# A change to a kernel

A Trainium2 kernel in Tile. Each change is traced through the code before it is run; then its result is given, and at the end why.

## The inputs

From the reference program:

~~~python
D_MODEL = 1024
BATCH = 1
SEQ = 256
DEPTH = 2
N_EVEN = (DEPTH + 1) // 2
N_ODD = DEPTH // 2
N_SUB = 3
D_FF = 2816
EPS = 1e-6
POOL_WINDOWS = (2, 4, 8, 16)
POOL_GROUPS = len(POOL_WINDOWS)
POOL_WIDTH = D_MODEL // 2
POOL_GROUP_DIM = POOL_WIDTH // POOL_GROUPS
DIFF_HEADS = 4
DIFF_HEAD_DIM = 64
DIFF_V_DIM = 2 * DIFF_HEAD_DIM
DIFF_QK_WIDTH = DIFF_HEADS * 2 * DIFF_HEAD_DIM
DIFF_WIDTH = DIFF_HEADS * DIFF_V_DIM
Q_BLOCK = 128
EVEN_IN = POOL_WIDTH + 2 * DIFF_QK_WIDTH + DIFF_WIDTH
EVEN_MIX = POOL_WIDTH + DIFF_WIDTH
MLSTM_HEADS = 4
MLSTM_QK_DIM = 128
MLSTM_V_DIM = 256
MLSTM_CHUNK = 128
MLSTM_QK_WIDTH = MLSTM_HEADS * MLSTM_QK_DIM
MLSTM_V_WIDTH = MLSTM_HEADS * MLSTM_V_DIM
ODD_IN = 2 * MLSTM_QK_WIDTH + 2 * MLSTM_V_WIDTH + 2 * MLSTM_HEADS
ODD_MIX = MLSTM_V_WIDTH
kernel_name = "hybrid_pool_diffattn_mlstm_macaron_adaln"
~~~

The reference program's inputs, by name, type and shape:

~~~text
x: float32 [1, 256, 1024]
c: float32 [1, 1024]
w_mod: float32 [2, 1024, 9216]
b_mod: float32 [2, 9216]
norm_g: float32 [2, 3, 1024]
w_ffn_gate: float32 [2, 2, 1024, 2816]
w_ffn_up: float32 [2, 2, 1024, 2816]
w_ffn_down: float32 [2, 2, 2816, 1024]
w_in_even: float32 [1, 1024, 2048]
w_pool: float32 [1, 4, 128, 128]
pool_scale: float32 [1, 512]
diff_lambda: float32 [1, 4, 64]
diff_subln_g: float32 [1, 128]
w_out_even: float32 [1, 1024, 1024]
w_in_odd: float32 [1, 1024, 3080]
b_gates_odd: float32 [1, 2, 4]
mlstm_norm_g: float32 [1, 1024]
w_out_odd: float32 [1, 1024, 1024]
final_g: float32 [1024]
~~~

## The kernel

This version passes the check below. Parts that the changes do not touch are left out, as marked.

~~~python
from contextlib import ExitStack
import concourse.bass as bass
import concourse.tile as tile
from concourse import mybir
from concourse.masks import make_identity
from concourse._compat import with_exitstack
F32 = mybir.dt.float32
F32R = mybir.dt.float32r
AF = mybir.ActivationFunctionType
ALU = mybir.AluOpType
AX = mybir.AxisListType
P = 128
D = 1024
T = 256
KT = D // P
FF = 2816
NF = FF // P
DEPTH = 2
NSUB = 3
EPS = 1e-6
NEG = -1.0e30
CHUNK_UNITS = 16
HALF_UNITS = 8
WINDOWS = (2, 4, 8, 16)
LAMBDA_INIT = 0.2
NH = 4
XC = T + 2
def _blocks(text):
    return [(v[0], int(v[1])) for v in text.split()]
EVEN_IN_ORDER = _blocks("q0 k0 v0 q1 k1 v1 q2 k2 v2 q3 k3 v3 u3 u2 u1 u0")
EVEN_OFF = {"u": 0, "q": 4, "k": 8, "v": 12}
EVEN_OUT_K = (4, 5, 6, 3, 2, 7, 1, 0)
ODD_IN_ORDER = _blocks("k0 q0 v0 v1 k1 q1 v2 v3 k2 q2 v4 v5 k3 q3 v6 v7 o0 o1 o2 o3 o4 o5 o6 o7")
ODD_OFF = {"q": 0, "k": 4, "v": 8, "o": 16}
NSTART = 8
START_BLOCKS = [(f, i) for f in range(NSTART) for i in range(2)]
PACK, PACK2 = {}, {}
def _lay(d, items):
    o = 0
    for n, w in items:
        d[n] = (o, o + w)
        o += w
    return o
NPACK = _lay(PACK, (("norm_g", 48), ("final_g", 8), ("b_mod", 144), ("pool_scale", 4), ("subln_g", 1),
                    ("mlstm_g", 8), ("b_gates", 1)))
NPACK2 = _lay(PACK2, (("w_gates", 64), ("w_pool", 512), ("lam", 256)))
def sweep(blocks, ks, group=2, late=1):
    blocks, ks = list(blocks), list(ks)
    for b in blocks[:group]:
        for k in ks[:-late]:
            yield b, k
    for k in ks[-late:]:
        for b in blocks[:group]:
            yield b, k
    for b in blocks[group:]:
        for k in ks:
            yield b, k
def ffn_blocks():
    return [(f, i) for f in range(NF) for i in range(2)]
def ffn_sweep(first):
    if not first:
        yield from sweep(ffn_blocks(), range(KT))
        return
    for k in range(KT):
        for b in START_BLOCKS:
            yield b, k
    for b in ffn_blocks()[len(START_BLOCKS):]:
        for k in range(KT):
            yield b, k
# ... lines 70 to 84 left out
def mod_order():
    out = []
    for g in range(0, DEPTH * NSUB * 3, 3):
        norm = [(g + w) * KT + k for k in range(KT) for w in range(2)]
        out += norm
        if g:
            out[-2 * KT:-2 * KT] = [(g - 1) * KT + k for k in range(KT)]
    return out + [(DEPTH * NSUB * 3 - 1) * KT + k for k in range(KT)]
MOD_POINTS = ((8, 8), (41, 32), (72, 44), (104, 56), (124, 68), (145, 72))
def mod_schedule(nchunks):
    out = []
    for j in range(nchunks):
        v = 8.0 if j <= MOD_POINTS[0][0] else 72.0
        for (a, va), (b, vb) in zip(MOD_POINTS, MOD_POINTS[1:]):
            if a < j <= b:
                v = va + (vb - va) * (j - a) / (b - a)
        out.append(int(v + 1e-9))
    return out
@with_exitstack
def trunk_kernel(ctx: ExitStack, tc: tile.TileContext, xT, crow, pack, pack2, wst, mst, outT):
    nc = tc.nc
    nchunks = wst.shape[0]
    const = ctx.enter_context(tc.tile_pool(name="const", bufs=1))
    raw_pool = ctx.enter_context(tc.tile_pool(name="raw", bufs=5))
    wh_pool = ctx.enter_context(tc.tile_pool(name="wh", bufs=4))
    wl_pool = ctx.enter_context(tc.tile_pool(name="wl", bufs=4))
    hid = ctx.enter_context(tc.tile_pool(name="hid", bufs=46))
    tmp = ctx.enter_context(tc.tile_pool(name="tmp", bufs=2))
    small = ctx.enter_context(tc.tile_pool(name="small", bufs=2))
    ps_one = ctx.enter_context(tc.tile_pool(name="ps_one", bufs=8, space=bass.MemoryType.PSUM))
    uid = [0]
    def nm(s):
        uid[0] += 1
        return f"{s}_{uid[0]}"
    def one():
        return ps_one.tile([P, 512], F32, tag="one", name=nm("one"))
    def slot(dt=F32):
        return hid.tile([P, XC], dt, tag="hid", name=nm("hid"))
    def scol(n, w=1, bufs=None):
        kw = {} if bufs is None else {"bufs": bufs}
        return small.tile([P, w], F32, tag=n, name=nm(n), **kw)
    pk = const.tile([P, NPACK], F32, name="pk")
    pk2 = const.tile([P, NPACK2], F32, name="pk2")
    cact = const.tile([P, D], F32, name="cact")
    xa = const.tile([P, KT, T], F32, name="xa")
    x = [xa[:, k, :] for k in range(KT)]
    xh = [const.tile([P, XC], F32R, name=f"xh{k}") for k in range(KT)]
    xl = [const.tile([P, XC], F32R, name=f"xl{k}") for k in range(KT)]
    rext = const.tile([P, XC], F32, name="rext")
    ident = const.tile([P, P], F32, name="ident")
    ones = const.tile([P, P], F32, name="ones")
    mhalf = const.tile([P, 2], F32, name="mhalf")
    modc = [const.tile([P, KT], F32, name=f"mod{g}") for g in range(DEPTH * NSUB * 3)]
    masks3 = const.tile([P, 3 * P], F32R, name="masks3")
    identr = const.tile([P, P], F32R, name="identr")
    maskT = const.tile([P, P], F32, name="maskT")
    tri = const.tile([P, P], F32, name="tri")
    band = const.tile([P, len(WINDOWS), 3 * P], F32, name="band")
    wgh = const.tile([P, 64], F32R, name="wgh")
    wgl = const.tile([P, 64], F32R, name="wgl")
    def pcol(n, i=0, w=1):
        if n in PACK:
            return pk[:, PACK[n][0] + i:PACK[n][0] + i + w]
        return pk2[:, PACK2[n][0] + i:PACK2[n][0] + i + w]
    cr = raw_pool.tile([P, 2048], F32, tag="raw", name="cr")[0:1, 0:D]
# ... lines 150 to 155 left out
        ps = one()
        nc.tensor.matmul(ps, lhsT=ones[0:1, :], rhs=cr[:, i * 512:(i + 1) * 512], start=True, stop=True)
# ... lines 158 to 161 left out
    def constants():
        m3 = tmp.tile([P, 2, 3 * P], F32, tag="sc", name="m3")[:, 0, :]
        nc.gpsimd.memset(m3, 0.0)
        for i in (0, 2):
            nc.gpsimd.affine_select(out=m3[:, i * P:(i + 1) * P], in_=m3[:, i * P:(i + 1) * P], pattern=[[-1, P]],
                                    compare_op=ALU.is_ge, fill=NEG, base=0, channel_multiplier=1)
        nc.vector.tensor_copy(masks3, m3)
        nc.vector.tensor_copy(identr, ident)
        nc.gpsimd.memset(maskT, 0.0)
        nc.gpsimd.affine_select(out=maskT, in_=maskT, pattern=[[1, P]], compare_op=ALU.is_ge,
                                fill=NEG, base=0, channel_multiplier=-1)
        nc.gpsimd.memset(tri, 1.0)
        nc.gpsimd.affine_select(out=tri, in_=tri, pattern=[[1, P]], compare_op=ALU.is_ge,
                                fill=0.0, base=0, channel_multiplier=-1)
        for g, w in enumerate(WINDOWS):
            nc.gpsimd.memset(band[:, g, :], 1.0 / w)
            for t in range(w - 1):
                nc.gpsimd.memset(band[:, g, t:t + 1], 1.0 / (t + 1))
            for lo, n in ((0, T), (T, P)):
                m = band[:, g, lo:lo + n]
                nc.gpsimd.affine_select(out=m, in_=m, pattern=[[1, n]], compare_op=ALU.is_ge, fill=0.0,
                                        base=0, channel_multiplier=-1)
                nc.gpsimd.affine_select(out=m, in_=m, pattern=[[-1, n]], compare_op=ALU.is_ge, fill=0.0,
                                        base=w - 1, channel_multiplier=1)
                nc.gpsimd.tensor_tensor(out=m[:, 0:P], in0=m[:, 0:P], in1=ident, op=ALU.subtract)
        nc.sync.dma_start(pk2, pack2)
        nc.vector.tensor_copy(wgh, pcol("w_gates", 0, 64))
        nc.vector.tensor_tensor(out=wgl, in0=pcol("w_gates", 0, 64), in1=wgh.bitcast(F32), op=ALU.subtract)
# ... lines 190 to 193 left out
    def mod_chunk(parts=1):
        m = mod_done[0]
        mod_done[0] += 1
        r = raw_pool.tile([P, 2048], F32, tag="raw", name=nm("rawm"))
        w = 2048 // parts
        for i in range(parts):
            nc.sync.dma_start(r[:, i * w:(i + 1) * w], mst[m][:, i * w:(i + 1) * w])
        mod_wait.append((m, r))
    def mod_sums(keep):
        while len(mod_wait) > keep:
            m, r = mod_wait.pop(0)
            for i in range(2):
                n = mods[2 * m + i]
                ri = r[:, i * D:(i + 1) * D]
                nc.vector.tensor_tensor_reduce(
                    out=ri, in0=ri, in1=cact, scale=1.0, scalar=0.0,
                    op0=ALU.mult, op1=ALU.add, accum_out=modc[n // KT][:, n % KT:n % KT + 1])
                mod_ready[n] = True
# ... lines 212 to 215 left out
    def load_half(i):
        c, sl = i // 2, slice((i % 2) * 1024, (i % 2 + 1) * 1024)
        if i % 2 == 0:
            raws[c] = raw_pool.tile([P, 2048], F32, tag="raw", name=nm("raww"))
            loaded[0] = c + 1
        nc.sync.dma_start(raws[c][:, sl], wst[c][:, sl])
    def split_to(h):
        while split_done[0] <= min(h, 2 * nchunks - 1):
            i = split_done[0]
            split_done[0] += 1
            c = i // 2
            if loaded[0] <= c:
                while mod_done[0] < mod_sched[c]:
                    mod_chunk()
                raws[c] = raw_pool.tile([P, 2048], F32, tag="raw", name=nm("raww"))
                nc.sync.dma_start(raws[c], wst[c])
                loaded[0] = c + 1
            src = raws[c][:, (i % 2) * 1024:(i % 2 + 1) * 1024]
            whs[i] = wh_pool.tile([P, 1024], F32R, tag="wh", name=nm("wh"))
            wls[i] = wl_pool.tile([P, 1024], F32R, tag="wl", name=nm("wl"))
            nc.scalar.activation(whs[i], src, AF.Copy)
            ins = nc.vector.tensor_tensor(out=wls[i], in0=src, in1=whs[i].bitcast(F32), op=ALU.subtract)
            if i % 2 == 1:
                with tc.issue_after(ins.ins):
                    mod_sums(0)
    lanes = []
    def step(lane):
        try:
            lane[1] = unit_next[0] + next(lane[0])
        except StopIteration:
            lanes.remove(lane)
    def spawn(gen):
        lanes.append([gen, unit_next[0]])
        step(lanes[-1])
    def tick():
        for lane in list(lanes):
            if lane in lanes and lane[1] <= unit_next[0]:
                step(lane)
    def run_until(cond):
        while not cond():
            assert lanes
            for lane in list(lanes):
                if lane in lanes:
                    step(lane)
    def unit():
        u = unit_next[0]
        h = u // HALF_UNITS
        split_to(h + look[0])
        tick()
        unit_next[0] += 1
        sl = slice((u % HALF_UNITS) * P, (u % HALF_UNITS + 1) * P)
        return whs[h][:, sl], wls[h][:, sl]
    def mm3(out, r, start, stop, skip=False):
        wh, wl = unit()
        rh, rl = r
        nc.tensor.matmul(out, lhsT=wh, rhs=rh, start=start, stop=False, skip_group_check=skip)
        nc.tensor.matmul(out, lhsT=wl, rhs=rh, start=False, stop=False, skip_group_check=skip)
        nc.tensor.matmul(out, lhsT=wh, rhs=rl, start=False, stop=stop, skip_group_check=skip)
    def gemm(order, ks, rhs, out, done):
        ks = list(ks)
        for b, k in order:
            mm3(out(b), rhs(k), k == ks[0], k == ks[-1])
            if k == ks[-1]:
                done(b)
    A_cols, B_cols, G_cols = {}, {}, {}
    def mod_cols(l, s, k0, k1):
        g0 = (l * NSUB + s) * 3
        if (l, s) not in A_cols:
            A_cols[(l, s)], B_cols[(l, s)] = scol("acol", KT), scol("bcol", KT)
        a, b, sc = A_cols[(l, s)], B_cols[(l, s)], scol("sc", KT)
        while not all((g0 + w) * KT + k in mod_ready for w in range(2) for k in range(k0, k1)):
            mod_sums(len(mod_wait) - 1)
        sl = slice(k0, k1)
        w = k1 - k0
        nc.vector.tensor_tensor(out=b[:, sl], in0=modc[g0][:, sl], in1=pcol("b_mod", g0 * KT + k0, w), op=ALU.add)
        nc.vector.tensor_tensor(out=sc[:, sl], in0=modc[g0 + 1][:, sl], in1=pcol("b_mod", (g0 + 1) * KT + k0, w),
                                op=ALU.add)
        nc.vector.scalar_tensor_tensor(out=a[:, sl], in0=sc[:, sl], scalar=1.0,
                                       in1=pcol("norm_g", (l * NSUB + s) * KT + k0, w), op0=ALU.add, op1=ALU.mult)
    def gate_cols(l, s):
        g0 = (l * NSUB + s) * 3 + 2
        g = scol("gcol", KT)
        while not all(g0 * KT + k in mod_ready for k in range(KT)):
            mod_sums(len(mod_wait) - 1)
        nc.vector.tensor_tensor(out=g, in0=modc[g0], in1=pcol("b_mod", g0 * KT, KT), op=ALU.add)
        if s != 1:
            nc.vector.tensor_scalar(out=g, in0=g, scalar1=0.5, scalar2=None, op0=ALU.mult)
        G_cols[(l, s)] = g
    stat = {}
    def square(k, eng, alone=False):
        if k == 0:
            stat["acc"], stat["sq"] = tmp.tile([P, T], F32, tag="acc", name=nm("acc")), None
            nc.scalar.activation(stat["acc"], x[k], AF.Square)
            return
        sq = tmp.tile([P, T], F32, tag="sq", name=nm("sq"))
        nc.scalar.activation(sq, x[k], AF.Square)
        if alone:
            stat["sq"] = sq
        else:
            eng.tensor_tensor(out=stat["acc"], in0=stat["acc"], in1=sq, op=ALU.add)
    def prep_x(k, key):
        ak = A_cols[key][:, k:k + 1]
        bk = B_cols[key][:, k:k + 1].broadcast_to([P, 2])
        nc.scalar.activation(xh[k][:, 0:T], x[k], AF.Copy, scale=ak)
        nc.vector.scalar_tensor_tensor(out=xl[k][:, 0:T], in0=x[k], scalar=ak, in1=xh[k][:, 0:T].bitcast(F32),
                                       op0=ALU.mult, op1=ALU.subtract)
        nc.vector.tensor_copy(xh[k][:, T:XC], bk)
        nc.vector.tensor_tensor(out=xl[k][:, T:XC], in0=bk, in1=xh[k][:, T:XC].bitcast(F32), op=ALU.subtract)
    def rstd_cols(ss, n, width, tag):
        v = scol(tag + "v", width)
        nc.vector.tensor_scalar(out=v, in0=ss, scalar1=1.0 / n, scalar2=EPS, op0=ALU.mult, op1=ALU.add)
        r = scol(tag + "r", width)
        nc.gpsimd.tensor_tensor(out=r, in0=v, in1=mhalf[:, 0:width], op=ALU.pow)
        return r
    def stats_sum():
        ps = one()
        for i in range(2):
            sl = slice(i * P, (i + 1) * P)
            parts = [v for v in (stat["acc"], stat["sq"]) if v is not None]
            for j, v in enumerate(parts):
                nc.tensor.matmul(ps[:, i:i + 1], lhsT=v[:, sl], rhs=ones[:, 0:1], start=j == 0,
                                 stop=j == len(parts) - 1)
        r = rstd_cols(ps[:, 0:2], D, 2, "n")
        stat["rcol"] = r
    def stats_bcast():
        ps = one()
        for i in range(2):
            nc.tensor.matmul(ps[:, i * P:(i + 1) * P], lhsT=stat["rcol"][:, i:i + 1].broadcast_to([P, P]), rhs=ident,
                             start=True, stop=True)
        return ps[:, 0:T]
    ready = {"stats": False, "wait": []}
    def stats_lane(wait, then=None):
        yield wait
        stats_sum()
        yield 7
        ps = stats_bcast()
        nc.scalar.activation(rext[:, 0:T], ps, AF.Copy)
        ready["stats"] = True
        for f in ready["wait"]:
            f()
        ready["wait"] = []
        if then is not None:
            then()
    def after_stats(f):
        if ready["stats"]:
            f()
        else:
            ready["wait"].append(f)
    def residual(l, s, n, ps, nxt):
        nc.vector.scalar_tensor_tensor(out=x[n], in0=ps, scalar=G_cols[(l, s)][:, n:n + 1], in1=x[n],
                                       op0=ALU.mult, op1=ALU.add)
        if nxt is not None:
            prep_x(n, nxt)
            square(n, nc.gpsimd)
        else:
            square(n, nc.gpsimd, n == KT - 1)
            nc.scalar.activation(fin[:, n, :], x[n], AF.Copy, scale=pcol("final_g", n))
    def to_x(l, s, order, ks, rhs, nxt):
        outs = {}
        def out(n):
            if n not in outs:
                outs[n] = one()
            return outs[n][:, 0:T]
        def done(n):
            if n == 0:
                gate_cols(l, s)
            if nxt is not None:
                mod_cols(*nxt, n, n + 1)
            residual(l, s, n, outs.pop(n)[:, 0:T], nxt)
        gemm(order, ks, rhs, out, done)
    def swiglu(f, hs, gate, bias_g, up, bias_u):
        sg = tmp.tile([P, T], F32, tag="sg", name=nm("sg"))
        nc.scalar.activation(sg, gate, AF.Silu, bias=bias_g)
        h = tmp.tile([P, T], F32, tag="h", name=nm("h"))
        nc.vector.scalar_tensor_tensor(out=h, in0=up, scalar=bias_u, in1=sg, op0=ALU.add, op1=ALU.mult)
        hh, hl = slot(F32R), slot(F32R)
        nc.scalar.activation(hh[:, 0:T], h, AF.Copy)
        nc.gpsimd.tensor_tensor(out=hl[:, 0:T], in0=h, in1=hh[:, 0:T].bitcast(F32), op=ALU.subtract)
        hs[f] = (hh[:, 0:T], hl[:, 0:T])
    def ffn(l, s, nxt):
        hs, ts = {}, {}
        def done(b):
            f, i = b
            if i == 0:
                return
            def evac():
                t = tmp.tile([P, 2, XC], F32, tag="t", name=nm("t"))
                for i in range(2):
                    nc.vector.tensor_tensor(out=t[:, i, :], in0=ts.pop((f, i))[:, 0:XC], in1=rext, op=ALU.mult)
                swiglu(f, hs, t[:, 0, 0:T], t[:, 0, T:T + 1], t[:, 1, 0:T], t[:, 1, T:T + 1])
            after_stats(evac)
        def out(b):
            if b not in ts:
                ts[b] = one()
            return ts[b][:, 0:XC]
        ready["stats"] = False
        spawn(stats_lane(15))
        gemm(ffn_sweep(False), range(KT), lambda k: (xh[k], xl[k]), out, done)
        to_x(l, s, sweep(range(KT), range(NF)), range(NF), lambda f: hs[f], nxt)
    def first_ffn(nxt):
        hs, ts, xn = {}, {}, []
        mod_chunk(2)
        nc.sync.dma_start(pk, pack)
        for i in range(2):
            load_half(i)
        for k in range(KT):
            square(k, nc.vector)
        mod_sums(0)
        stats_sum()
        nc.scalar.activation(rext[:, 0:T], stats_bcast(), AF.Copy)
        for k in range(KT):
            xn.append(slot()[:, 0:T])
            eng = nc.vector if k == 0 else nc.gpsimd
            eng.tensor_tensor(out=xn[k], in0=x[k], in1=rext[:, 0:T], op=ALU.mult)
        def bank(f):
            if f not in ts:
                ts[f] = one()
            return ts[f]
        def out(b):
            f, i = b
            return bank(f)[:, i * T:(i + 1) * T]
        def done(b):
            f, i = b
            if i == 1:
                t = ts.pop(f)
                swiglu(f, hs, t[:, 0:T], 0.0, t[:, T:2 * T], 0.0)
        order = list(ffn_sweep(True))
        nb = len(START_BLOCKS)
        nh = 2
        look[0] = 0
        for k in range(KT):
            if k:
                mod_chunk()
                mod_sums(0)
            while nh * HALF_UNITS < (k + 1) * nb:
                load_half(nh)
                nh += 1
            mod_cols(0, 0, k, k + 1)
            a, b = (v[(0, 0)][:, k:k + 1] for v in (A_cols, B_cols))
            nc.scalar.activation(xh[k][:, 0:T], xn[k], AF.Identity, bias=b, scale=a)
            nc.scalar.activation(xn[k], xn[k], AF.Identity, bias=b, scale=a)
            nc.vector.tensor_tensor(out=xl[k][:, 0:T], in0=xn[k], in1=xh[k][:, 0:T].bitcast(F32), op=ALU.subtract)
            split_to(((k + 1) * nb - 1) // HALF_UNITS)
            for b, _ in order[k * nb:(k + 1) * nb]:
                mm3(out(b), (xh[k][:, 0:T], xl[k][:, 0:T]), k == 0 and b[1] == 0, k == KT - 1, True)
                if k == KT - 1:
                    done(b)
        look[0] = 2
        constants()
        gemm(order[KT * nb:], range(KT), lambda k: (xh[k][:, 0:T], xl[k][:, 0:T]), out, done)
        to_x(0, 0, sweep(range(KT), range(NF)), range(NF), lambda f: hs[f], nxt)
    def split_y(src, col):
        yh, yl = slot(F32R), slot(F32R)
        nc.scalar.activation(yh[:, 0:T], src, AF.Copy, scale=col)
        nc.vector.scalar_tensor_tensor(out=yl[:, 0:T], in0=src, scalar=col, in1=yh[:, 0:T].bitcast(F32),
                                       op0=ALU.mult, op1=ALU.subtract)
        return yh[:, 0:T], yl[:, 0:T]
    def in_proj(blocks, then, done):
        outs = {}
        def out(b):
            if b not in outs:
                outs[b] = one()
            return outs[b][:, 0:XC]
        def evac(b):
            t = tmp.tile([P, XC], F32, tag="ti", name=nm("ti"))
            nc.vector.tensor_tensor(out=t, in0=outs.pop(b)[:, 0:XC], in1=rext, op=ALU.mult)
            done(b, t[:, 0:T], t[:, T:T + 1])
        ready["stats"] = False
        spawn(stats_lane(15, then))
        gemm(sweep(blocks, range(KT)), range(KT), lambda k: (xh[k], xl[k]), out,
             lambda b: after_stats(lambda: evac(b)))
    def keep(src, bias):
        p = slot()
        nc.scalar.activation(p[:, 0:T], src, AF.Identity, bias=bias)
        return p
    def even_mixer(l, nxt):
        lamc = scol("lamc", 4)
        gc = scol("gc")
        parts, vT, ys = {}, {}, {}
        def scalars():
            for i in range(2):
                la = pcol("lam", 128 * i, 64)
                nc.vector.tensor_tensor_reduce(
                    out=la, in0=la, in1=pcol("lam", 128 * i + 64, 64), scale=1.0, scalar=0.0,
                    op0=ALU.mult, op1=ALU.add, accum_out=lamc[:, i:i + 1])
            nc.scalar.activation(lamc[:, 0:2], lamc[:, 0:2], AF.Exp)
            nc.vector.tensor_tensor(out=lamc[:, 2:3], in0=lamc[:, 1:2], in1=lamc[:, 0:1], op=ALU.subtract)
            nc.vector.tensor_scalar(out=lamc[:, 3:4], in0=lamc[:, 2:3], scalar1=LAMBDA_INIT, scalar2=None,
                                    op0=ALU.subtract)
            nc.vector.tensor_scalar(out=gc, in0=pcol("subln_g"), scalar1=1.0 - LAMBDA_INIT, scalar2=None,
                                    op0=ALU.mult)
        def head(h):
# ... lines 508 to 518 left out
            sc = tmp.tile([P, 2, 3 * P], F32, tag="sc", name=nm("sc"))
            cols = (slice(0, P), slice(P, 3 * P))
            mx, nb, sm, r = (small.tile([P, 2, 2], F32, tag=n, name=nm(n)) for n in ("mx", "nb", "sm", "rs"))
# ... lines 522 to 525 left out
            for i in range(2):
                for c in range(2):
                    nc.scalar.activation(sc[:, c, cols[i]], pp[c][:, cols[i]], AF.Exp, bias=nb[:, i, c:c + 1],
                                         scale=0.125, accum_out=sm[:, i, c:c + 1])
            nc.vector.reciprocal(r, sm)
            r1 = scol("r1", 2)
            nc.vector.tensor_scalar(out=r1, in0=r[:, :, 1], scalar1=lamc[:, 3:4], scalar2=None, op0=ALU.mult)
            for i in range(2):
                nc.scalar.activation(sc[:, 0, cols[i]], sc[:, 0, cols[i]], AF.Copy, scale=r[:, i, 0:1])
                nc.vector.scalar_tensor_tensor(out=sc[:, 0, cols[i]], in0=sc[:, 1, cols[i]], scalar=r1[:, i:i + 1],
                                               in1=sc[:, 0, cols[i]], op0=ALU.mult, op1=ALU.add)
            yield 28
            pt = one()
            for j in range(3):
                nc.tensor.transpose(out=pt[:, j * P:(j + 1) * P], in_=sc[:, 0, j * P:(j + 1) * P], identity=ident)
            aT = tmp.tile([P, 3 * P], F32, tag="aT", name=nm("aT"), bufs=4)
            nc.scalar.activation(aT, pt[:, 0:3 * P], AF.Copy)
            yield 12
            while h not in vT:
                yield 1
            po = one()
            nc.tensor.matmul(po[:, 0:P], lhsT=aT[:, 0:P], rhs=vT[h][:, 0:P], start=True, stop=True)
            nc.tensor.matmul(po[:, P:T], lhsT=aT[:, P:2 * P], rhs=vT[h][:, 0:P], start=True, stop=False)
            nc.tensor.matmul(po[:, P:T], lhsT=aT[:, 2 * P:3 * P], rhs=vT[h][:, P:T], start=False, stop=True)
            ss = scol("ss", 2)
            oq = slot()
            for i in range(2):
                sl = slice(i * P, (i + 1) * P)
# ... lines 554 to 560 left out
            for i in range(2):
                sl = slice(i * P, (i + 1) * P)
                nc.tensor.transpose(out=py[:, sl], in_=oq[:, sl], identity=ident)
            ys[4 + h] = split_y(py[:, 0:T], gc)
        def turn_v(i):
            yield 12
            p = parts.pop(("v", i))
            pt = one()
            for j in range(2):
                nc.tensor.transpose(out=pt[:, j * P:(j + 1) * P], in_=p[:, j * P:(j + 1) * P], identity=ident)
            v = slot()
            nc.scalar.activation(v[:, 0:T], pt[:, 0:T], AF.Copy)
            yield 9
            vT[i] = v
        def pool_group(g, src, bias):
            u = keep(src, bias)
            yield 16
            pz = one()
            for i in range(2):
                sl = slice(i * P, (i + 1) * P)
                nc.tensor.matmul(pz[:, sl], lhsT=u[:, sl], rhs=pcol("w_pool", g * P, P), start=True, stop=True)
            z = slot()
            nc.scalar.activation(z[:, 0:T], pz[:, 0:T], AF.Copy)
            yield 18
            ps = one()
            nc.tensor.matmul(ps[:, 0:P], lhsT=z[:, 0:P], rhs=band[:, g, 0:P], start=True, stop=True)
            nc.tensor.matmul(ps[:, P:T], lhsT=z[:, 0:P], rhs=band[:, g, P:T], start=True, stop=False)
            nc.tensor.matmul(ps[:, P:T], lhsT=z[:, P:T], rhs=band[:, g, T:3 * P], start=False, stop=True)
            ys[g] = split_y(ps[:, 0:T], pcol("pool_scale", g))
        def done(blk, src, bias):
            kind, i = blk
            if kind == "u":
                spawn(pool_group(i, src, bias))
                return
            parts[blk] = keep(src, bias)
            if kind == "v":
                spawn(turn_v(i))
            if kind == "k":
                spawn(head(i))
        def rhs(k):
            run_until(lambda: k in ys)
            return ys[k]
        in_proj(EVEN_IN_ORDER, scalars, done)
        to_x(l, 1, sweep(range(KT), EVEN_OUT_K, 3, 2), EVEN_OUT_K, rhs, nxt)
    def odd_mixer(l, nxt):
        st = {"ready": False, "dw": {}, "qw": {}}
        QS = 128.0 ** -0.5
        parts, ST, kTw, qp, hnT, ys = {}, {}, {}, {}, {}, {}
        hg = scol("hg", 8)
        def new(n):
            return small.tile([P, 2, 4], F32, tag=n, name=nm(n))
        def gates():
            yield 1
            pg = one()
            for k in range(KT):
                sl = slice(8 * k, 8 * k + 8)
# ... lines 617 to 621 left out
            gb = small.tile([8, 1], F32, tag="gb", name=nm("gb"))
# ... lines 623 to 630 left out
            g = small.tile([P, 2, 8], F32, tag="gt", name=nm("gt"))
# ... lines 632 to 654 left out
            rw = small.tile([4, 512], F32, tag="rw", name=nm("rw"), bufs=1)
            nc.vector.tensor_copy(rw, pr[0:4, :])
            mr = small.tile([4, T], F32, tag="mr", name=nm("mr"), bufs=1)
            mp = small.tile([4, 1], F32, tag="mp", name=nm("mp"))
            zr = small.tile([4, P], F32, tag="zr", name=nm("zr"), bufs=1)
# ... lines 660 to 665 left out
            dg = small.tile([4, 2, 4], F32, tag="dg4", name=nm("dg4"))
# ... lines 667 to 676 left out
            mc = small.tile([P, 4, 4], F32, tag="mc", name=nm("mc"))
# ... lines 678 to 697 left out
        def head_qk(h):
            yield 10
            while not st["ready"]:
                yield 1
            yield 4 * h
            q, kk = parts.pop(("q", h)), parts.pop(("k", h))
            pq = one()
            ps, pt = pq[:, 0:T], pq[:, T:2 * T]
            for c in range(2):
                sl = slice(c * P, (c + 1) * P)
                nc.tensor.matmul(ps[:, sl], lhsT=kk[:, sl], rhs=q[:, sl], start=True, stop=True)
            s = slot()
            nc.vector.scalar_tensor_tensor(out=s[:, 0:T], in0=ps[:, 0:T], scalar=QS, in1=st["dw"].pop(h)[:, 0:T],
                                           op0=ALU.mult, op1=ALU.mult)
            nc.tensor.transpose(out=pt[:, 0:P], in_=kk[:, 0:P], identity=ident)
            kw, qw = slot(), slot()
            nc.scalar.activation(kw[:, 0:P], pt[:, 0:P], AF.Copy, scale=st["wc"][:, h:h + 1])
            nc.vector.tensor_tensor(out=qw[:, 0:P], in0=q[:, P:T], in1=st["qw"].pop(h)[:, 0:P], op=ALU.mult)
            yield 6
            ST[h], kTw[h], qp[h] = s, kw, qw
        def head_v(h):
            yield 9
            va = tmp.tile([P, 2, XC], F32, tag="va", name=nm("va"))
            pt = one().rearrange("p (a b) -> p a b", a=2)
            for c in range(2):
                for j in range(2):
                    nc.tensor.transpose(out=pt[:, c, j * P:(j + 1) * P],
                                        in_=parts[("v", 2 * h + j)][:, c * P:(c + 1) * P], identity=ident)
            nc.scalar.activation(va[:, :, 0:T], pt[:, :, 0:T], AF.Copy)
            nc.vector.memset(va[:, :, T:T + 1], 1.0)
            yield 6
            while h not in ST:
                yield 1
            NV = T + 1
            pc = one()
            nc.tensor.matmul(pc[:, 0:NV], lhsT=kTw[h][:, 0:P], rhs=va[:, 0, 0:NV], start=True, stop=True)
            cp = slot()
            nc.scalar.activation(cp[:, 0:NV], pc[:, 0:NV], AF.Copy)
            yield 8
            num = [one(), one()]
            nc.tensor.matmul(num[0][:, 0:NV], lhsT=ST[h][:, 0:P], rhs=va[:, 0, 0:NV], start=True, stop=True)
            nc.tensor.matmul(num[1][:, 0:NV], lhsT=ST[h][:, P:T], rhs=va[:, 1, 0:NV], start=True, stop=False)
            nc.tensor.matmul(num[1][:, 0:NV], lhsT=qp[h][:, 0:P], rhs=cp[:, 0:NV], start=False, stop=True)
            r, ss = scol("dr", 2), scol("dss", 2)
            hq = [slot(), slot()]
            for c in range(2):
                nc.scalar.activation(r[:, c:c + 1], num[c][:, T:NV], AF.Abs)
            nc.vector.tensor_tensor(out=r, in0=r, in1=st["thr"][:, :, h], op=ALU.max)
            nc.vector.reciprocal(r, r)
            for c in range(2):
                nc.scalar.activation(hq[c][:, 0:T], num[c][:, 0:T], AF.Square, scale=r[:, c:c + 1],
                                     accum_out=ss[:, c:c + 1])
            rr = rstd_cols(ss, T, 2, "h")
            nc.vector.tensor_tensor(out=rr, in0=rr, in1=r, op=ALU.mult)
            for c in range(2):
                nc.scalar.activation(hq[c][:, 0:T], num[c][:, 0:T], AF.Copy, scale=rr[:, c:c + 1])
            yield 20
            pt = one().rearrange("p (a b) -> p a b", a=2)
            for j in range(2):
                for c in range(2):
                    nc.tensor.transpose(out=pt[:, j, c * P:(c + 1) * P], in_=hq[c][:, j * P:(j + 1) * P],
                                        identity=ident)
            for j in range(2):
                hn = slot()
                nc.scalar.activation(hn[:, 0:T], pt[:, j, 0:T], AF.Copy, scale=hg[:, 2 * h + j:2 * h + j + 1])
                hnT[2 * h + j] = hn
        def done(blk, src, bias):
            kind, i = blk
            if kind == "o":
                hb = scol("hb")
                nc.vector.tensor_scalar(out=hb, in0=bias, scalar1=0.5, scalar2=None, op0=ALU.mult)
                th = slot()
                nc.scalar.activation(th[:, 0:T], src, AF.Tanh, bias=hb, scale=0.5)
                spawn(gate_h(i, th))
                return
            parts[blk] = keep(src, bias)
            if kind == "q":
                spawn(head_qk(i))
            if kind == "v" and i % 2 == 1:
                spawn(head_v(i // 2))
        def gate_h(i, th):
            while i not in hnT:
                yield 1
            y = slot()[:, 0:T]
            nc.vector.scalar_tensor_tensor(out=y, in0=th[:, 0:T], scalar=1.0, in1=hnT[i][:, 0:T],
                                           op0=ALU.add, op1=ALU.mult)
            yh, yl = slot(F32R), slot(F32R)
            nc.scalar.activation(yh[:, 0:T], y, AF.Copy)
            nc.vector.tensor_tensor(out=yl[:, 0:T], in0=y, in1=yh[:, 0:T].bitcast(F32), op=ALU.subtract)
            ys[i] = (yh[:, 0:T], yl[:, 0:T])
        def rhs(k):
            run_until(lambda: k in ys)
            return ys[k]
        in_proj(ODD_IN_ORDER, lambda: spawn(gates()), done)
        to_x(l, 1, sweep(range(KT), range(KT), 4, 2), range(KT), rhs, nxt)
    fin = None
    for l in range(DEPTH):
        if l == 0:
            first_ffn((l, 1))
        else:
            ffn(l, 0, (l, 1))
        if l % 2 == 0:
            even_mixer(l, (l, 2))
        else:
            odd_mixer(l, (l, 2))
        last = l + 1 == DEPTH
        if last:
            fin = raw_pool.tile([P, KT, T], F32, tag="raw", name="fin")
        ffn(l, 2, None if last else (l + 1, 0))
    stats_sum()
    ps = stats_bcast().rearrange("p (a t) -> p a t", a=1)
    nc.scalar.activation(rext[:, 0:T], ps[:, 0, :], AF.Copy)
    rb = rext[:, 0:T].rearrange("p (a t) -> p a t", a=1)
    for eng, src, k, w in ((nc.vector, ps, 0, 1), (nc.gpsimd, rb, 6, 2), (nc.vector, ps, 1, 2), (nc.vector, ps, 3, 2),
                           (nc.vector, ps, 5, 1)):
        eng.tensor_tensor(out=fin[:, k:k + w, :], in0=src.broadcast_to([P, w, T]), in1=fin[:, k:k + w, :], op=ALU.mult)
        nc.sync.dma_start(outT[:, k:k + w, :], fin[:, k:k + w, :])
def kernel(**inputs):
# ... lines 816 to 838 left out
    def cols(v):
        return np.ascontiguousarray(v.reshape(-1, P).T)
    pack, pack2 = np.zeros((P, NPACK), np.float32), np.zeros((P, NPACK2), np.float32)
    def put(n, v):
        to, at = (pack, PACK[n]) if n in PACK else (pack2, PACK2[n])
        to[:, at[0]:at[1]] = v
# ... lines 845 to 860 left out
    args = [nc.dram_tensor(n, v.shape, F32, kind="ExternalInput").ap() for n, v in arrays.items()]
    args.append(nc.dram_tensor("outT", (P, KT, T), F32, kind="ExternalOutput").ap())
# ... lines 863 to 868 left out
~~~

## The check

Each version is built for the chip and then run in the instruction-level simulator with its race detector on. The run must end, and the outputs must be finite and agree with the reference within bounds. A version can fail by a data race, a semaphore race, a deadlock, NaN or inf, wrong values, a read of memory that it has not written, or a refusal by the build. The simulator fills memory that was never written with NaN and refuses most reads of bytes that still belong to an earlier tile. Tile gives a tile its slot at its first write; tiles of one tag take their slots in the order in which the code first writes them, while other ready work may be reordered; a deadlock over slots is found when the kernel is built.

## Change 1, to the kernel above

~~~diff
--- before.py
+++ after.py
@@ -33,6 +33,7 @@
 ODD_IN_ORDER = _blocks("k0 q0 v0 v1 k1 q1 v2 v3 k2 q2 v4 v5 k3 q3 v6 v7 o0 o1 o2 o3 o4 o5 o6 o7")
 ODD_OFF = {"q": 0, "k": 4, "v": 8, "o": 16}
 NSTART = 8
+NEARLY = 5
 START_BLOCKS = [(f, i) for f in range(NSTART) for i in range(2)]
 PACK, PACK2 = {}, {}
 def _lay(d, items):
@@ -108,18 +109,35 @@
     raw_pool = ctx.enter_context(tc.tile_pool(name="raw", bufs=5))
     wh_pool = ctx.enter_context(tc.tile_pool(name="wh", bufs=4))
     wl_pool = ctx.enter_context(tc.tile_pool(name="wl", bufs=4))
-    hid = ctx.enter_context(tc.tile_pool(name="hid", bufs=46))
+    hid = ctx.enter_context(tc.tile_pool(name="hid", bufs=23))
     tmp = ctx.enter_context(tc.tile_pool(name="tmp", bufs=2))
     small = ctx.enter_context(tc.tile_pool(name="small", bufs=2))
-    ps_one = ctx.enter_context(tc.tile_pool(name="ps_one", bufs=8, space=bass.MemoryType.PSUM))
+    ps_one = ctx.enter_context(tc.tile_pool(name="ps_one", bufs=4, space=bass.MemoryType.PSUM))
+    ps_two = ctx.enter_context(tc.tile_pool(name="ps_two", bufs=2, space=bass.MemoryType.PSUM))
     uid = [0]
     def nm(s):
         uid[0] += 1
         return f"{s}_{uid[0]}"
+    banks = {"turn": 0, "all": False, "half": None}
+    def two():
+        return ps_two.tile([P, 2, 512], F32, tag="two", name=nm("two"))
     def one():
+        if banks["half"] is not None:
+            t, banks["half"] = banks["half"], None
+            return t[:, 1, :]
+        banks["turn"] = (banks["turn"] + 1) % 6
+        if banks["all"] and banks["turn"] >= 4:
+            banks["half"] = two()
+            return banks["half"][:, 0, :]
         return ps_one.tile([P, 512], F32, tag="one", name=nm("one"))
-    def slot(dt=F32):
-        return hid.tile([P, XC], dt, tag="hid", name=nm("hid"))
+    spare = []
+    def slot():
+        if not spare:
+            t = hid.tile([P, 2, XC], F32, tag="hid", name=nm("hid"))
+            spare.extend((t[:, 1, :], t[:, 0, :]))
+        return spare.pop()
+    def pair():
+        return hid.tile([P, 2 * XC], F32R, tag="hid", name=nm("hid"))[:, 0:2 * T]
     def scol(n, w=1, bufs=None):
         kw = {} if bufs is None else {"bufs": bufs}
         return small.tile([P, w], F32, tag=n, name=nm(n), **kw)
@@ -130,6 +148,7 @@
     x = [xa[:, k, :] for k in range(KT)]
     xh = [const.tile([P, XC], F32R, name=f"xh{k}") for k in range(KT)]
     xl = [const.tile([P, XC], F32R, name=f"xl{k}") for k in range(KT)]
+    xs = [const.tile([P, 2 * T], F32R, name=f"xs{k}") for k in range(KT)]
     rext = const.tile([P, XC], F32, name="rext")
     ident = const.tile([P, P], F32, name="ident")
     ones = const.tile([P, P], F32, name="ones")
@@ -271,10 +290,17 @@
         nc.tensor.matmul(out, lhsT=wh, rhs=rh, start=start, stop=False, skip_group_check=skip)
         nc.tensor.matmul(out, lhsT=wl, rhs=rh, start=False, stop=False, skip_group_check=skip)
         nc.tensor.matmul(out, lhsT=wh, rhs=rl, start=False, stop=stop, skip_group_check=skip)
-    def gemm(order, ks, rhs, out, done):
+    def mm2(out, r, start, stop):
+        wh, wl = unit()
+        nc.tensor.matmul(out[:, 0:T], lhsT=wl, rhs=r[:, 0:T], start=start, stop=False, skip_group_check=True)
+        nc.tensor.matmul(out, lhsT=wh, rhs=r, start=False, stop=stop, skip_group_check=True)
+    def gemm(order, ks, rhs, out, done, early=()):
         ks = list(ks)
         for b, k in order:
-            mm3(out(b), rhs(k), k == ks[0], k == ks[-1])
+            if b in early:
+                mm3(out(b)[:, 0:XC], (xh[k], xl[k]), k == ks[0], k == ks[-1])
+            else:
+                mm2(out(b), rhs(k), k == ks[0], k == ks[-1])
             if k == ks[-1]:
                 done(b)
     A_cols, B_cols, G_cols = {}, {}, {}
@@ -343,8 +369,8 @@
             nc.tensor.matmul(ps[:, i * P:(i + 1) * P], lhsT=stat["rcol"][:, i:i + 1].broadcast_to([P, P]), rhs=ident,
                              start=True, stop=True)
         return ps[:, 0:T]
-    ready = {"stats": False, "wait": []}
-    def stats_lane(wait, then=None):
+    ready = {"stats": False, "wait": [], "x": -1}
+    def stats_lane(wait, key, then=None):
         yield wait
         stats_sum()
         yield 7
@@ -356,14 +382,29 @@
         ready["wait"] = []
         if then is not None:
             then()
+        a, b = A_cols[key], B_cols[key]
+        for k in range(KT):
+            yield 5
+            xn = tmp.tile([P, T], F32, tag="sq", name=nm("xn"))
+            nc.gpsimd.tensor_tensor(out=xn, in0=x[k], in1=rext[:, 0:T], op=ALU.mult)
+            norm_x(k, xn, a[:, k:k + 1], b[:, k:k + 1])
+            ready["x"] = k
+    def norm_x(k, xn, a, b):
+        nc.scalar.activation(xs[k][:, 0:T], xn, AF.Identity, bias=b, scale=a)
+        nc.scalar.activation(xn, xn, AF.Identity, bias=b, scale=a)
+        nc.vector.tensor_tensor(out=xs[k][:, T:2 * T], in0=xn, in1=xs[k][:, 0:T].bitcast(F32), op=ALU.subtract)
+    def normed(k):
+        run_until(lambda: ready["x"] >= k)
+        return xs[k]
     def after_stats(f):
         if ready["stats"]:
             f()
         else:
             ready["wait"].append(f)
     def residual(l, s, n, ps, nxt):
-        nc.vector.scalar_tensor_tensor(out=x[n], in0=ps, scalar=G_cols[(l, s)][:, n:n + 1], in1=x[n],
-                                       op0=ALU.mult, op1=ALU.add)
+        for i in range(2):
+            nc.vector.scalar_tensor_tensor(out=x[n], in0=ps[:, i * T:(i + 1) * T], scalar=G_cols[(l, s)][:, n:n + 1],
+                                           in1=x[n], op0=ALU.mult, op1=ALU.add)
         if nxt is not None:
             prep_x(n, nxt)
             square(n, nc.gpsimd)
@@ -375,25 +416,30 @@
         def out(n):
             if n not in outs:
                 outs[n] = one()
-            return outs[n][:, 0:T]
+            return outs[n]
         def done(n):
             if n == 0:
                 gate_cols(l, s)
             if nxt is not None:
                 mod_cols(*nxt, n, n + 1)
-            residual(l, s, n, outs.pop(n)[:, 0:T], nxt)
+            residual(l, s, n, outs.pop(n), nxt)
         gemm(order, ks, rhs, out, done)
     def swiglu(f, hs, gate, bias_g, up, bias_u):
         sg = tmp.tile([P, T], F32, tag="sg", name=nm("sg"))
         nc.scalar.activation(sg, gate, AF.Silu, bias=bias_g)
         h = tmp.tile([P, T], F32, tag="h", name=nm("h"))
         nc.vector.scalar_tensor_tensor(out=h, in0=up, scalar=bias_u, in1=sg, op0=ALU.add, op1=ALU.mult)
-        hh, hl = slot(F32R), slot(F32R)
-        nc.scalar.activation(hh[:, 0:T], h, AF.Copy)
-        nc.gpsimd.tensor_tensor(out=hl[:, 0:T], in0=h, in1=hh[:, 0:T].bitcast(F32), op=ALU.subtract)
-        hs[f] = (hh[:, 0:T], hl[:, 0:T])
+        hs[f] = pair()
+        nc.scalar.activation(hs[f][:, 0:T], h, AF.Copy)
+        nc.gpsimd.tensor_tensor(out=hs[f][:, T:2 * T], in0=h, in1=hs[f][:, 0:T].bitcast(F32), op=ALU.subtract)
+    def swiglu_two(f, hs, t):
+        g = tmp.tile([P, 2, XC], F32, tag="t", name=nm("t"))[:, :, 0:T]
+        nc.scalar.activation(g, t[:, :, T:2 * T], AF.Copy)
+        nc.vector.tensor_tensor(out=g, in0=t[:, :, 0:T], in1=g, op=ALU.add)
+        swiglu(f, hs, g[:, 0, :], 0.0, g[:, 1, :], 0.0)
     def ffn(l, s, nxt):
         hs, ts = {}, {}
+        early = [b for b in ffn_blocks() if b[0] < NEARLY]
         def done(b):
             f, i = b
             if i == 0:
@@ -403,17 +449,26 @@
                 for i in range(2):
                     nc.vector.tensor_tensor(out=t[:, i, :], in0=ts.pop((f, i))[:, 0:XC], in1=rext, op=ALU.mult)
                 swiglu(f, hs, t[:, 0, 0:T], t[:, 0, T:T + 1], t[:, 1, 0:T], t[:, 1, T:T + 1])
-            after_stats(evac)
+            if b in early:
+                after_stats(evac)
+            else:
+                swiglu_two(f, hs, ts.pop(f))
         def out(b):
-            if b not in ts:
-                ts[b] = one()
-            return ts[b][:, 0:XC]
-        ready["stats"] = False
-        spawn(stats_lane(15))
-        gemm(ffn_sweep(False), range(KT), lambda k: (xh[k], xl[k]), out, done)
+            f, i = b
+            if b in early:
+                if b not in ts:
+                    ts[b] = one()
+                return ts[b]
+            if f not in ts:
+                ts[f] = two()
+            return ts[f][:, i, :]
+        ready["stats"], ready["x"] = False, -1
+        spawn(stats_lane(15, (l, s)))
+        gemm(ffn_sweep(False), range(KT), normed, out, done, early)
         to_x(l, s, sweep(range(KT), range(NF)), range(NF), lambda f: hs[f], nxt)
     def first_ffn(nxt):
         hs, ts, xn = {}, {}, []
+        banks["all"] = True
         mod_chunk(2)
         nc.sync.dma_start(pk, pack)
         for i in range(2):
@@ -427,18 +482,19 @@
             xn.append(slot()[:, 0:T])
             eng = nc.vector if k == 0 else nc.gpsimd
             eng.tensor_tensor(out=xn[k], in0=x[k], in1=rext[:, 0:T], op=ALU.mult)
-        def bank(f):
-            if f not in ts:
-                ts[f] = one()
-            return ts[f]
         def out(b):
             f, i = b
-            return bank(f)[:, i * T:(i + 1) * T]
+            if f not in ts:
+                ts[f] = one() if f < NSTART else two()
+            return ts[f][:, i * T:(i + 1) * T] if f < NSTART else ts[f][:, i, :]
         def done(b):
             f, i = b
             if i == 1:
                 t = ts.pop(f)
-                swiglu(f, hs, t[:, 0:T], 0.0, t[:, T:2 * T], 0.0)
+                if f < NSTART:
+                    swiglu(f, hs, t[:, 0:T], 0.0, t[:, T:2 * T], 0.0)
+                else:
+                    swiglu_two(f, hs, t)
         order = list(ffn_sweep(True))
         nb = len(START_BLOCKS)
         nh = 2
@@ -452,42 +508,47 @@
                 nh += 1
             mod_cols(0, 0, k, k + 1)
             a, b = (v[(0, 0)][:, k:k + 1] for v in (A_cols, B_cols))
-            nc.scalar.activation(xh[k][:, 0:T], xn[k], AF.Identity, bias=b, scale=a)
-            nc.scalar.activation(xn[k], xn[k], AF.Identity, bias=b, scale=a)
-            nc.vector.tensor_tensor(out=xl[k][:, 0:T], in0=xn[k], in1=xh[k][:, 0:T].bitcast(F32), op=ALU.subtract)
+            norm_x(k, xn[k], a, b)
             split_to(((k + 1) * nb - 1) // HALF_UNITS)
             for b, _ in order[k * nb:(k + 1) * nb]:
-                mm3(out(b), (xh[k][:, 0:T], xl[k][:, 0:T]), k == 0 and b[1] == 0, k == KT - 1, True)
+                mm3(out(b), (xs[k][:, 0:T], xs[k][:, T:2 * T]), k == 0 and b[1] == 0, k == KT - 1, True)
                 if k == KT - 1:
                     done(b)
         look[0] = 2
+        banks["all"] = False
         constants()
-        gemm(order[KT * nb:], range(KT), lambda k: (xh[k][:, 0:T], xl[k][:, 0:T]), out, done)
+        gemm(order[KT * nb:], range(KT), lambda k: xs[k], out, done)
         to_x(0, 0, sweep(range(KT), range(NF)), range(NF), lambda f: hs[f], nxt)
     def split_y(src, col):
-        yh, yl = slot(F32R), slot(F32R)
-        nc.scalar.activation(yh[:, 0:T], src, AF.Copy, scale=col)
-        nc.vector.scalar_tensor_tensor(out=yl[:, 0:T], in0=src, scalar=col, in1=yh[:, 0:T].bitcast(F32),
+        y = pair()
+        nc.scalar.activation(y[:, 0:T], src, AF.Copy, scale=col)
+        nc.vector.scalar_tensor_tensor(out=y[:, T:2 * T], in0=src, scalar=col, in1=y[:, 0:T].bitcast(F32),
                                        op0=ALU.mult, op1=ALU.subtract)
-        return yh[:, 0:T], yl[:, 0:T]
-    def in_proj(blocks, then, done):
+        return y
+    def in_proj(key, blocks, then, done):
         outs = {}
+        early = blocks[:2 * NEARLY]
         def out(b):
             if b not in outs:
                 outs[b] = one()
-            return outs[b][:, 0:XC]
+            return outs[b]
         def evac(b):
-            t = tmp.tile([P, XC], F32, tag="ti", name=nm("ti"))
+            t = tmp.tile([P, 2, XC], F32, tag="t", name=nm("ti"))[:, 0, :]
             nc.vector.tensor_tensor(out=t, in0=outs.pop(b)[:, 0:XC], in1=rext, op=ALU.mult)
-            done(b, t[:, 0:T], t[:, T:T + 1])
-        ready["stats"] = False
-        spawn(stats_lane(15, then))
-        gemm(sweep(blocks, range(KT)), range(KT), lambda k: (xh[k], xl[k]), out,
-             lambda b: after_stats(lambda: evac(b)))
-    def keep(src, bias):
-        p = slot()
-        nc.scalar.activation(p[:, 0:T], src, AF.Identity, bias=bias)
-        return p
+            p = slot()[:, 0:T]
+            nc.scalar.activation(p, t[:, 0:T], AF.Identity, bias=t[:, T:T + 1])
+            done(b, p)
+        def landed(b):
+            if b in early:
+                after_stats(lambda: evac(b))
+                return
+            ps, p = outs.pop(b), slot()[:, 0:T]
+            nc.scalar.activation(p, ps[:, T:2 * T], AF.Copy)
+            nc.vector.tensor_tensor(out=p, in0=ps[:, 0:T], in1=p, op=ALU.add)
+            done(b, p)
+        ready["stats"], ready["x"] = False, -1
+        spawn(stats_lane(15, key, then))
+        gemm(sweep(blocks, range(KT)), range(KT), normed, out, landed, early)
     def even_mixer(l, nxt):
         lamc = scol("lamc", 4)
         gc = scol("gc")
@@ -538,7 +599,7 @@
             pt = one()
             for j in range(3):
                 nc.tensor.transpose(out=pt[:, j * P:(j + 1) * P], in_=sc[:, 0, j * P:(j + 1) * P], identity=ident)
-            aT = tmp.tile([P, 3 * P], F32, tag="aT", name=nm("aT"), bufs=4)
+            aT = tmp.tile([P, 3 * P], F32, tag="aT", name=nm("aT"), bufs=3)
             nc.scalar.activation(aT, pt[:, 0:3 * P], AF.Copy)
             yield 12
             while h not in vT:
@@ -572,8 +633,7 @@
             nc.scalar.activation(v[:, 0:T], pt[:, 0:T], AF.Copy)
             yield 9
             vT[i] = v
-        def pool_group(g, src, bias):
-            u = keep(src, bias)
+        def pool_group(g, u):
             yield 16
             pz = one()
             for i in range(2):
@@ -587,12 +647,12 @@
             nc.tensor.matmul(ps[:, P:T], lhsT=z[:, 0:P], rhs=band[:, g, P:T], start=True, stop=False)
             nc.tensor.matmul(ps[:, P:T], lhsT=z[:, P:T], rhs=band[:, g, T:3 * P], start=False, stop=True)
             ys[g] = split_y(ps[:, 0:T], pcol("pool_scale", g))
-        def done(blk, src, bias):
+        def done(blk, p):
             kind, i = blk
             if kind == "u":
-                spawn(pool_group(i, src, bias))
+                spawn(pool_group(i, p))
                 return
-            parts[blk] = keep(src, bias)
+            parts[blk] = p
             if kind == "v":
                 spawn(turn_v(i))
             if kind == "k":
@@ -600,7 +660,7 @@
         def rhs(k):
             run_until(lambda: k in ys)
             return ys[k]
-        in_proj(EVEN_IN_ORDER, scalars, done)
+        in_proj((l, 1), EVEN_IN_ORDER, scalars, done)
         to_x(l, 1, sweep(range(KT), EVEN_OUT_K, 3, 2), EVEN_OUT_K, rhs, nxt)
     def odd_mixer(l, nxt):
         st = {"ready": False, "dw": {}, "qw": {}}
@@ -717,7 +777,7 @@
             ST[h], kTw[h], qp[h] = s, kw, qw
         def head_v(h):
             yield 9
-            va = tmp.tile([P, 2, XC], F32, tag="va", name=nm("va"))
+            va = tmp.tile([P, 2, XC], F32, tag="t", name=nm("va"))
             pt = one().rearrange("p (a b) -> p a b", a=2)
             for c in range(2):
                 for j in range(2):
@@ -761,16 +821,13 @@
                 hn = slot()
                 nc.scalar.activation(hn[:, 0:T], pt[:, j, 0:T], AF.Copy, scale=hg[:, 2 * h + j:2 * h + j + 1])
                 hnT[2 * h + j] = hn
-        def done(blk, src, bias):
+        def done(blk, p):
             kind, i = blk
             if kind == "o":
-                hb = scol("hb")
-                nc.vector.tensor_scalar(out=hb, in0=bias, scalar1=0.5, scalar2=None, op0=ALU.mult)
-                th = slot()
-                nc.scalar.activation(th[:, 0:T], src, AF.Tanh, bias=hb, scale=0.5)
-                spawn(gate_h(i, th))
+                nc.scalar.activation(p, p, AF.Tanh, scale=0.5)
+                spawn(gate_h(i, p))
                 return
-            parts[blk] = keep(src, bias)
+            parts[blk] = p
             if kind == "q":
                 spawn(head_qk(i))
             if kind == "v" and i % 2 == 1:
@@ -779,16 +836,15 @@
             while i not in hnT:
                 yield 1
             y = slot()[:, 0:T]
-            nc.vector.scalar_tensor_tensor(out=y, in0=th[:, 0:T], scalar=1.0, in1=hnT[i][:, 0:T],
+            nc.vector.scalar_tensor_tensor(out=y, in0=th, scalar=1.0, in1=hnT[i][:, 0:T],
                                            op0=ALU.add, op1=ALU.mult)
-            yh, yl = slot(F32R), slot(F32R)
-            nc.scalar.activation(yh[:, 0:T], y, AF.Copy)
-            nc.vector.tensor_tensor(out=yl[:, 0:T], in0=y, in1=yh[:, 0:T].bitcast(F32), op=ALU.subtract)
-            ys[i] = (yh[:, 0:T], yl[:, 0:T])
+            ys[i] = pair()
+            nc.scalar.activation(ys[i][:, 0:T], y, AF.Copy)
+            nc.vector.tensor_tensor(out=ys[i][:, T:2 * T], in0=y, in1=ys[i][:, 0:T].bitcast(F32), op=ALU.subtract)
         def rhs(k):
             run_until(lambda: k in ys)
             return ys[k]
-        in_proj(ODD_IN_ORDER, lambda: spawn(gates()), done)
+        in_proj((l, 1), ODD_IN_ORDER, lambda: spawn(gates()), done)
         to_x(l, 1, sweep(range(KT), range(KT), 4, 2), range(KT), rhs, nxt)
     fin = None
     for l in range(DEPTH):
@@ -796,10 +852,12 @@
             first_ffn((l, 1))
         else:
             ffn(l, 0, (l, 1))
+        banks["all"] = True
         if l % 2 == 0:
             even_mixer(l, (l, 2))
         else:
             odd_mixer(l, (l, 2))
+        banks["all"], banks["half"] = False, None
         last = l + 1 == DEPTH
         if last:
             fin = raw_pool.tile([P, KT, T], F32, tag="raw", name="fin")
~~~

### Trace

1. Hunks in order.
 - `NEARLY = 5` is new.
 - `hid` goes from 46 to 23 buffers, each now twice as wide. `ps_one` goes from 8 to 4 banks. `ps_two` is new: 2 buffers of `[P, 2, 512]`, two banks each.
 - `one()` becomes a rotation over `banks`; `slot()` hands out halves; `pair()` is new.
 - `xs` is new: 8 tiles of `[P, 512]` F32R.
 - `mm2` is new, and `gemm` gains `early`.
 - `stats_lane` gains a normalising loop with `norm_x` and `normed`.
 - `residual` adds two halves of a bank.
 - `swiglu` uses `pair()`; `swiglu_two` is new.
 - `ffn` and `first_ffn` use both PSUM pools; `first_ffn` sets `banks["all"]`.
 - `split_y`, `in_proj` and the mixers' `done` functions are reshaped. Tags `ti` and `va` merge into `t`; `aT` drops to 3 buffers; `hb` goes.
 - The main loop sets `banks` around the mixers.

2. PSUM space: 4 × 1 bank plus 2 × 2 banks is 8 banks of 2 KiB. It fits. Each half `t[:, i, :]` is 512 fp32, exactly one bank, so no matmul crosses a bank.

3. SBUF space, in bytes per partition.
 - `const` before `xs`: 856+3328+4096+8192+16512+1032+512+512+8+576+1536+512+512+512+6144+512 = 45352.
 - `xs` adds 16384, `raw` 40960, `wh` and `wl` 32768, `hid` 23 × 2064 = 47472.
 - `tmp`: sc 6144, acc/sq/sg/h 8192, t 4128, aT 4608, which is 23072.
 - The sum is 206008. The printed `small` tags add about 5 KiB with rounding, and rounding elsewhere adds under 1 KiB. Against about 208 KiB that is close, but the `new(n)` tags and the head's left-out lines keep the exact total from being formed. The verdict cannot rest on space.

4. `mm2`: can the first matmul's `start` hurt the second half? The first writes columns 0..255 with `start` at the first k. By the Trainium skill's PSUM page this clears the written-bits of the whole 2 KiB bank. The second, `nc.tensor.matmul(out, lhsT=wh, rhs=r, start=False, ...)`, then adds on columns 0..255 and overwrites 256..511, where the bits are clear. The result is wl·rh + wh·rh on the left and wh·rl on the right. The sum in `residual`, `swiglu_two` and `landed` is the old three-term product. One group owns each bank, so no neighbour is cleared.

5. Operands. `residual` and `swiglu_two` read one PSUM input per VectorE instruction; `swiglu_two` first copies the right halves to SBUF through ScalarE. In the changed lines GpSimd reads only `x`, `rext`, `h` and `hs` and writes `xn` and `hs`, all in SBUF. These are legal.

6. `xs`: who writes it before `normed` reads it? `stats_lane` starts at +15, reaches the broadcast at +22, then takes eight trips at 5 units, k = 0 at +27, k = 7 at about +62. Early blocks take 10 × 8 = 80 units. At unit 80 all are traced, and `run_until(lambda: ready["x"] >= k)` forces any that are not. In `first_ffn`, `norm_x(k, xn[k], a, b)` precedes that k's matmuls. Closed.

7. The new `one()` in `first_ffn`: do eight simultaneously open accumulators fit the rotation? The initial state is `"turn": 0`. The printed `ps = one()` with `rhs=cr[:, i * 512:(i + 1) * 512]` over `cr[0:1, 0:D]`, D = 1024, implies two trips, i = 0 and 1. Those set turn to 1 and 2, both plain `ps_one` tiles. The loop header is left out, but the slice width fixes the count.

8. Then `banks["all"] = True`, and the calls continue:
 - `stats_sum`: turn 3, `ps_one`.
 - `stats_bcast`: turn 4, and `banks["turn"] >= 4`, so `two()` gives tile A; it returns A half 0 and leaves A half 1 in `banks["half"]`.
 - k = 0, block (0,0): `ts[f] = one()` takes A half 1 for f = 0; turn stays 4.
 - f = 1: turn 5, new `two()` tile B, half 0. f = 2: B half 1.
 - f = 3, 4, 5, 6: turns 0, 1, 2, 3, all four `ps_one` slots. Their earlier users (two `cact` sums and `stats_sum`) are finished producers with no later reader.
 - f = 7: turn 4 again, so `two()` for a third tile, C.

9. Can C get a slot? `ps_two` has `bufs=2`. A is still held by f = 0 and B by f = 1 and 2. The broadcast half of A is done, but a slot is released only after every accessor of the tile, and f = 0 is an accessor until its last evacuation. `done(b)` runs only at `k == KT - 1`. So C waits for f = 0's (or f = 1 and 2's) k = 7 matmuls and their `swiglu`.

10. Might the scheduler save it by letting f = 0 run ahead of the stalled f = 7? Each k uses 16 units, two weight halves: half 2k for f = 0..3 and half 2k+1 for f = 4..7. The f = 7 matmuls of k read half 2k+1. While C has no slot, halves 1, 3, 5 and 7 each keep an unfinished reader. `wh` and `wl` have `bufs=4`, and tiles of a tag are first written in code order, so half 8, needed for k = 4 by f = 0, cannot be placed. f = 0 never reaches k = 7, which needs half 14. The cycle is C → release of A or B → k = 7 of f = 0..2 → half 14 → half 8 → release of halves 1, 3, 5, 7 → f = 7's matmuls → C. If TensorE keeps code order it closes sooner, at f = 7's first matmul.

11. Is the count sensitive to unseen calls? With a prior count of 0, 1, 3, 4 or 5, f = 0 does not land on a second half and the eight accumulators occupy exactly the eight banks. Only 2 prior calls (mod 6) misaligns them, and 2 is what the printed loop implies. The left-out stretches before `first_ffn` could hold another `one()`; nothing printed shows one. `mod_chunk`, `mod_sums`, `load_half` and `square` call none.

12. Remaining places.
 - `banks["half"]` is not reset at the end of `first_ffn`; C half 1 would go to a later `one()`, which is disjoint memory and only lengthens C's hold.
 - Tag `t` now mixes `va` with evacuations in the odd mixer. `va` for head 0 comes at about +41, head 1 at about +73, and the last early evacuation at about +80. The first must have been read by then, which depends on left-out `gates` lines. This is a second slot hazard, open.
 - `aT` with 3 buffers for four heads depends on each `vT`, and v0..v2 come early, with v3 twelfth in the order; it looks harmless.
 - Folding the bias into `xs` by `AF.Identity` with scale and bias matches the removed `Identity` and bias terms; `Tanh` with scale 0.5 on the full p equals the old halved bias.

13. Weighing: the arithmetic holds as far as it is printed, and space is tight but undecided. The third `two()` in `first_ffn`, requested while both `ps_two` slots carry open accumulators, is met first and on every schedule. The forecast is a slot deadlock found while the kernel is built, with the left-out calls to `one()` as the main doubt.

Verdict before the run: it deadlocks (chance of passing: 14 in 100).

### Result

The version deadlocked.

~~~text
DeadlockException: Deadlock detected!
Tile two_33_278 (needed by I-279, InstMatmult from kernel.py::290) is waiting for a slot of tag 'two' of pool 'ps_two' (bufs=2); all of that tag's slots are held by two_16_198, two_28_237.
Tile wh_58_509 (needed by I-511, InstActivation from kernel.py::255) is waiting for a slot of tag 'wh' of pool 'wh' (bufs=4); all of that tag's slots are held by wh_26_227, wh_39_303, wh_46_373, wh_53_443.
Tile raww_113_915 (needed by I-916, InstDMACopy from kernel.py::250) is waiting for a slot of tag 'raw' of pool 'raw' (bufs=5); all of that tag's slots are held by raww_108_905, raww_56_499, raww_63_569, raww_70_639, raww_77_709.
If the tiles on a line above must be live at the same time, raise bufs= for their tag or give some of them another tag.
  line 921, in kernel: with _tile.TileContext(nc) as tc:
~~~

## Trying a fix

Steps 8 and 9 found this: two_33_278 is tile C for f = 7, while two_16_198 (A) and two_28_237 (B) hold both `ps_two` slots; the `wh` and `raw` lines follow from it, as in step 10. The repair must align the eight accumulators with the eight banks.

~~~diff
--- before.py
+++ after.py
@@ -469,5 +469,4 @@
     def first_ffn(nxt):
         hs, ts, xn = {}, {}, []
-        banks["all"] = True
         mod_chunk(2)
         nc.sync.dma_start(pk, pack)
@@ -499,4 +498,5 @@
         nb = len(START_BLOCKS)
         nh = 2
+        banks["turn"], banks["all"] = 3, True
         look[0] = 0
         for k in range(KT):
~~~

The two statistics tiles now stay in `ps_one`, and no half is pending. From turn 3, f = 0 and 1 share one `two` tile, f = 2 and 3 the other, and f = 4 to 7 take the four `ps_one` slots, whatever was called before. The rotation's phase in the mixers does not move. The main risks are hidden: tag `t` shared with `va`, the 23 `hid` slots in the odd mixer, and values never yet reached. Chance of passing: 66 in 100.

The patched version deadlocked.

~~~text
DeadlockException: Deadlock detected!
Tile ti_1323_7804 (needed by I-7805, InstTensorTensor from kernel.py::537) is waiting for a slot of tag 't' of pool 'tmp' (bufs=2); all of that tag's slots are held by va_1278_7554, va_1319_7767.
Tile one_1342_7894 (needed by I-7895, InstMatmult from kernel.py::768) is waiting for a slot of tag 'one' of pool 'ps_one' (bufs=4); all of that tag's slots are held by one_1316_7757, one_1332_7846, one_1335_7871, one_1340_7882.
Tile wh_1366_7992 (needed by I-7994, InstActivation from kernel.py::255) is waiting for a slot of tag 'wh' of pool 'wh' (bufs=4); all of that tag's slots are held by wh_1317_7758, wh_1330_7840, wh_1338_7876, wh_1349_7927.
[cut]
~~~

### A second try, on top of the first

The third `two` tile is gone; this is another fault that the first one hid, the one step 12 left open. `ti_1323_7804` waits for tag `t`, whose two slots are held by `va_1278_7554` and `va_1319_7767`. Change 1 gave both the `va` tile and the evacuation tile of `in_proj` tag `t`. By step 12's count head 1's `va` comes at about unit 73 and block 9's evacuation at about 80. Head 0's `va` is read after that, behind `while h not in ST`, so the evacuation has no slot. The `one` and `wh` lines carry higher instruction numbers and likely follow; the message is cut. The evacuation needs slots that no waiting lane holds. A separate `va` tag costs 4128 bytes; tag `sg` is used only by `swiglu`, idle here, and grows by 8 bytes a buffer before rounding.

~~~diff
--- before.py
+++ after.py
@@ -534,5 +534,5 @@
             return outs[b]
         def evac(b):
-            t = tmp.tile([P, 2, XC], F32, tag="t", name=nm("ti"))[:, 0, :]
+            t = tmp.tile([P, XC], F32, tag="sg", name=nm("ti"))
             nc.vector.tensor_tensor(out=t, in0=outs.pop(b)[:, 0:XC], in1=rext, op=ALU.mult)
             p = slot()[:, 0:T]
~~~

In the odd mixer tag `t` now serves only `va`, two buffers for four heads, as in the kernel that passed. The evacuations rotate through `sg`, each read at once by the bias activation. Space grows by at most 64 bytes with rounding. What may still fail is the cut message's rest: the 23 `hid` slots late in the odd mixer, where half slots pin whole tiles, or the PSUM rotation. That keeps the chance well below certain. Chance of passing: 72 in 100.

The patched version passed the check.

The run confirms the bank alignment and the `sg` evacuation together; the simulator passed the patched version, which was not run on a chip. No run tested the `sg` edit alone. The patch cures both faults. It gives up tag `t` for `in_proj` evacuations, part of the change's merge, and the statistics of `first_ffn` no longer use `ps_two`; those of the mixers still may, since `banks["all"]` is True there. The mixers still set `banks["all"] = True` without setting `turn`, a place worth pinning.

## Why change 1 failed

The deciding rule is that a slot is freed only after all accesses to the whole tile. The broadcast had finished with its half of the first `two` tile, but f = 0 kept the other half open until `k == KT - 1`. Eight open sums fit eight banks only if they start on a whole tile. Before the change, eight separate `ps_one` banks had no halves to misalign.

The second fault follows the same rule over a tag. A lane that yields between writing a tile and its last read keeps the slot. Head 1 took the other slot of `t`, and the next evacuation stood in code order before the reads that would free head 0's tile. Those reads wait at `while h not in ST`, so on `gates`, which is partly left out; the second message supplies the order. Tiles of one tag take their slots in the order in which the code first writes them, so the `hid` tile that takes head 0's `s` in `head_qk` likely waits behind the one that the blocked evacuation writes. The matmul that waits in the `one` line is the first one in `head_qk`, whose lane sets `ST`. One holder, `one_1316`, is named just before `wh_1317` and head 1's `va_1319`, so it is likely the accumulator that the blocked evacuation would free. The message does not print which head asks for the bank. In the kernel before the change, `ti` and `va` had separate tags, so an evacuation never waited for a head's `va` tile.

On a chip. The build stops while the instructions are being ordered, so no program exists and nothing reaches a chip.

The trace in hindsight. Steps 8 to 10 decided the first fault: the held `wh` tiles are the weight halves 1, 3, 5 and 7, with half 8 waiting. Steps 7 and 11 rested on a left-out loop header, and the tile number supports their count. Fifteen names precede `two_16`: two bank calls, `rawm`, `raww`, `acc`, seven `sq`, `one`, `nv`, `nr`. So the prior count is 2, unless a left-out line takes a name.

The space that step 3 left undecided fits, since the patched version keeps the same pools and makes the `sg` buffers slightly larger. Step 12 left the hazard over tag `t` open for want of the `gates` lines. The second run showed that it does deadlock once the first fault is gone.

To carry over. When an allocator hands out halves of a shared tile by a running counter, count the calls from the first one and check that accumulators open together start on a whole tile; a finished user in one half does not free the slot while the other half is live. When two tags are merged, check that a tile held across a waiting lane does not take the slot that the main line needs to let that lane go on.
